# Heads phase: reordering the event timeline around the output normalisation, the weight loads and stores, and the start-up waits

A Trainium2 kernel in raw Bass, reviewed for correctness before it was run.

## The reference

~~~python
import jax, jax.numpy as jnp
from jax import lax
import numpy as np
D_MODEL = 1024
BATCH = 1
SEQ = 512
DEPTH = 1
DEC_BATCH = 1
DEC_SEQ = 1024
PAST_LEN = 128
MIX_WIDTH = D_MODEL
FNET_WIDTH = MIX_WIDTH // 2
FNET_GROUPS = 4
FNET_GROUP_DIM = FNET_WIDTH // FNET_GROUPS
HGRN_WIDTH = MIX_WIDTH - FNET_WIDTH
HGRN_HEADS = 4
HGRN_DK = 128
HGRN_DV = HGRN_WIDTH // HGRN_HEADS
QK_WIDTH = HGRN_HEADS * HGRN_DK
V_WIDTH = HGRN_HEADS * HGRN_DV
IN_WIDTH = FNET_WIDTH + 3 * QK_WIDTH + 2 * V_WIDTH
CHUNK = 64
N_EXPERTS = 16
EC_CAPACITY_FACTOR = 2
D_FF_EXPERT = 2 * D_MODEL
RMS_EPS = 1e-6
kernel_name = "fnet_hgrn2_expert_choice_hybrid_encoder"
def rms_norm(x, w):
    xf = x.astype(jnp.float32)
    y = xf * lax.rsqrt(jnp.mean(xf * xf, axis=-1, keepdims=True) + RMS_EPS)
    return (y * w.astype(jnp.float32)).astype(x.dtype)
def lower_bounds(lb_param):
    p = jax.nn.softmax(lb_param.astype(jnp.float32), axis=0)
    return jnp.maximum(jnp.cumsum(p, axis=0) - p[0:1], 0.0)
def hgrn2_gates(z, lb):
    zf = z.astype(jnp.float32)
    k = (1.0 - lb) * jax.nn.sigmoid(-zf)
    logf = jnp.logaddexp(jnp.log(lb), jnp.log1p(-lb) + jax.nn.log_sigmoid(zf))
    shape = z.shape[:2] + (HGRN_HEADS, HGRN_DK)
    return k.reshape(shape), logf.reshape(shape)
def chunked_gated_recurrence(q, k, v, logf):
    bsz, seq, nh, dk = q.shape
    dv = v.shape[-1]
    n_chunks = seq // CHUNK
    def to_chunks(a):
        return a.reshape(bsz, n_chunks, CHUNK, nh, a.shape[-1]).transpose(1, 0, 3, 2, 4)
    qc, kc, vc, gc = to_chunks(q), to_chunks(k), to_chunks(v), to_chunks(logf)
    causal_in_chunk = jnp.tril(jnp.ones((CHUNK, CHUNK), dtype=bool))[None, None, :, :, None]
    def step(state, inp):
        qb, kb, vb, gb = inp
        b = jnp.cumsum(gb, axis=2)
        diff = b[:, :, :, None, :] - b[:, :, None, :, :]
        decay = jnp.exp(jnp.where(causal_in_chunk, diff, -jnp.inf))
        scores = jnp.einsum("bhtd,bhsd,bhtsd->bhts", qb, kb, decay)
        o = (jnp.einsum("bhts,bhsv->bhtv", scores, vb)
             + jnp.einsum("bhtd,bhdv->bhtv", qb * jnp.exp(b), state))
        b_last = b[:, :, -1]
        state = (jnp.exp(b_last)[..., None] * state
                 + jnp.einsum("bhsd,bhsv->bhdv", kb * jnp.exp(b_last[:, :, None] - b), vb))
        return state, o
    state0 = jnp.zeros((bsz, nh, dk, dv), jnp.float32)
    _, oc = lax.scan(step, state0, (qc, kc, vc, gc))
    return oc.transpose(1, 0, 3, 2, 4).reshape(bsz, seq, nh, dv)
def hybrid_mixer(h, w_in, w_fnet, lb_f, lb_b, out_norm, w_out):
    bsz, seq, _ = h.shape
    proj = h @ w_in
    cuts = np.cumsum([FNET_WIDTH, QK_WIDTH, QK_WIDTH, QK_WIDTH, V_WIDTH]).tolist()
    u, q, zf, zb, iv, g = jnp.split(proj, cuts, axis=-1)
    ug = u.reshape(bsz, seq, FNET_GROUPS, FNET_GROUP_DIM).astype(jnp.float32)
    mixed = jnp.fft.fft2(ug, axes=(1, 3), norm="ortho").real.astype(h.dtype)
    y_fourier = jnp.einsum("blgc,gcd->blgd", mixed, w_fnet).reshape(bsz, seq, FNET_WIDTH)
    qh = jax.nn.silu(q).reshape(bsz, seq, HGRN_HEADS, HGRN_DK)
    vh = iv.reshape(bsz, seq, HGRN_HEADS, HGRN_DV)
    k_f, logf_f = hgrn2_gates(zf, lb_f)
    k_b, logf_b = hgrn2_gates(zb, lb_b)
    o_fwd = chunked_gated_recurrence(qh, k_f, vh, logf_f)
    o_bwd = jnp.flip(chunked_gated_recurrence(jnp.flip(qh, 1), jnp.flip(k_b, 1),
                                              jnp.flip(vh, 1), jnp.flip(logf_b, 1)), 1)
    gate = jax.nn.silu(g.reshape(bsz, seq, HGRN_HEADS, HGRN_DV).astype(jnp.float32))
    y_rec = (rms_norm(o_fwd + o_bwd, out_norm) * gate).astype(h.dtype).reshape(bsz, seq, V_WIDTH)
    return jnp.concatenate([y_fourier, y_rec], axis=-1) @ w_out
def expert_choice_ffn(h, w_router, w_gate, w_up, w_down):
    bsz, seq, d = h.shape
    n_tok = bsz * seq
    cap = EC_CAPACITY_FACTOR * n_tok // N_EXPERTS
    xt = h.reshape(n_tok, d)
    affinity = jax.nn.softmax((xt @ w_router).astype(jnp.float32), axis=-1)
    g, idx = lax.top_k(affinity.T, cap)
    xe = xt[idx]
    he = jax.nn.silu(jnp.einsum("ecd,edf->ecf", xe, w_gate)) * jnp.einsum("ecd,edf->ecf", xe, w_up)
    ye = (jnp.einsum("ecf,efd->ecd", he, w_down) * g[..., None]).astype(xt.dtype)
    out = jnp.zeros_like(xt).at[idx.reshape(-1)].add(ye.reshape(-1, d))
    return out.reshape(bsz, seq, d)
def encoder_trunk(x, lb_f_all, lb_b_all, norm_mix, w_in, w_fnet, hgrn_out_norm, w_out,
                  norm_ffn, w_router, w_gate, w_up, w_down, norm_final):
    for layer in range(DEPTH):
        h = rms_norm(x, norm_mix[layer])
        x = x + hybrid_mixer(h, w_in[layer], w_fnet[layer], lb_f_all[layer], lb_b_all[layer],
                             hgrn_out_norm[layer], w_out[layer])
        h = rms_norm(x, norm_ffn[layer])
        x = x + expert_choice_ffn(h, w_router[layer], w_gate[layer], w_up[layer], w_down[layer])
    return rms_norm(x, norm_final)
def setup_inputs(seed: int = 0) -> dict:
    key = jax.random.key(seed)
    ks = jax.random.split(key, 15)
    f32 = jnp.float32
    def dense(k, shape, fan_in):
        return jax.random.normal(k, shape, f32) * fan_in ** -0.5
    def gain(k, shape):
        return 1.0 + 0.02 * jax.random.normal(k, shape, f32)
    return {
        "x_prompt": jax.random.normal(ks[0], (BATCH, SEQ, D_MODEL), f32),
        "x_sample": jax.random.normal(ks[1], (DEC_BATCH, DEC_SEQ, D_MODEL), f32),
        "norm_mix": gain(ks[2], (DEPTH, D_MODEL)),
        "w_in": dense(ks[3], (DEPTH, D_MODEL, IN_WIDTH), D_MODEL),
        "w_fnet": dense(ks[4], (DEPTH, FNET_GROUPS, FNET_GROUP_DIM, FNET_GROUP_DIM), FNET_GROUP_DIM),
        "lb_fwd": 1.0 + 0.1 * jax.random.normal(ks[5], (DEPTH, QK_WIDTH), f32),
        "lb_bwd": 1.0 + 0.1 * jax.random.normal(ks[6], (DEPTH, QK_WIDTH), f32),
        "hgrn_out_norm": gain(ks[7], (DEPTH, HGRN_DV)),
        "w_out": dense(ks[8], (DEPTH, MIX_WIDTH, D_MODEL), MIX_WIDTH),
        "norm_ffn": gain(ks[9], (DEPTH, D_MODEL)),
        "w_router": dense(ks[10], (DEPTH, D_MODEL, N_EXPERTS), D_MODEL),
        "w_gate": dense(ks[11], (DEPTH, N_EXPERTS, D_MODEL, D_FF_EXPERT), D_MODEL),
        "w_up": dense(ks[12], (DEPTH, N_EXPERTS, D_MODEL, D_FF_EXPERT), D_MODEL),
        "w_down": dense(ks[13], (DEPTH, N_EXPERTS, D_FF_EXPERT, D_MODEL), D_FF_EXPERT),
        "norm_final": gain(ks[14], (D_MODEL,)),
    }
def reference(x_prompt, x_sample, norm_mix, w_in, w_fnet, lb_fwd, lb_bwd, hgrn_out_norm, w_out,
              norm_ffn, w_router, w_gate, w_up, w_down, norm_final):
    lb_f_all = lower_bounds(lb_fwd)
    lb_b_all = lower_bounds(lb_bwd)
    y_prompt = encoder_trunk(x_prompt, lb_f_all, lb_b_all, norm_mix, w_in, w_fnet, hgrn_out_norm, w_out,
                             norm_ffn, w_router, w_gate, w_up, w_down, norm_final)
    y_sample = encoder_trunk(x_sample, lb_f_all, lb_b_all, norm_mix, w_in, w_fnet, hgrn_out_norm, w_out,
                             norm_ffn, w_router, w_gate, w_up, w_down, norm_final)
    return (y_prompt, y_sample)
_drawn_inputs = setup_inputs
def setup_inputs(seed=0):
    import zlib
    import numpy as np
    out = dict(_drawn_inputs(seed))
    spreads = {}
    factors = {'norm_mix': 3.246, 'hgrn_out_norm': 5.335, 'norm_ffn': 3.715, 'norm_final': 2.872}
    for name, (base, spread) in spreads.items():
        noise = np.random.default_rng([zlib.crc32(name.encode()), seed]).standard_normal(out[name].shape)
        drawn = base * np.exp(spread * noise) if base else spread * noise
        out[name] = __import__('jax').numpy.asarray(drawn.astype(out[name].dtype))
    for name, factor in factors.items():
        out[name] = (out[name] * factor).astype(out[name].dtype)
    return out
~~~

## The kernel before

This version passed the check below.

Parts that the change does not touch are left out, as marked.

~~~python
from contextlib import ExitStack
import concourse.bass as bass
from concourse import mybir
import itertools
import numpy as np
F32 = mybir.dt.float32
F32R = mybir.dt.float32r
U32 = mybir.dt.uint32
U8 = mybir.dt.uint8
ALU = mybir.AluOpType
ACT = mybir.ActivationFunctionType
AX_X = mybir.AxisListType.X
P = 128
D = 1024
KT = D // P
BLK = 512
SEQS = ((0, 512), (512, 1024))
NT = 1536
NB = NT // BLK
TT = NT // P
CH = 4
HEADS = 4
GROUPS = 4
LEVELS = 7
EPS = 1e-6
HEAD_SRC = (4, 5, 1, 2, 3)
NJ = len(HEAD_SRC)
W_HALVES = 2 * (NJ * HEADS + GROUPS)
FIRST_HEAD = 2 * NJ
NE = 16
FF = 2048
CAP_S, CAP_P = 128, 64
CAP = CAP_S + CAP_P
ROWS, PROMPT_ROW = 48, 32
S_SLOTS, P_SLOTS = CAP_S // 8, CAP_P // 8
LISTS = ((0, 4, 0), (4, 4, 32), (8, 2, 64), (10, 2, 96))
LIST_ROWS = 96 + NE
PAUSES = ((0, 0, 0),) * 8 + ((2, 2, 1),) * 3 + ((1, 0, 0),)
CHUNKS = 12
# ... lines 40 to 49 left out
class HeadWeights:
    def __init__(self, nc, sb, sem, w_heads):
        self.nc, self.w_heads = nc, w_heads
        self.raw = sb("w_raw", [P, 2, KT // 2, P])
        self.hi = sb("w_hi", [P, NJ, KT, P], F32R)
        self.lo = sb("w_lo", [P, NJ, KT, P], F32R)
        self.loaded = [sem(f"w_loaded{i}") for i in range(2)]
        self.hi_done, self.lo_done = sem("w_hi_done"), sem("w_lo_done")
    def half(self, w, m):
        return w[:, m // 2 % NJ, (m % 2) * (KT // 2):(m % 2 + 1) * (KT // 2)]
    def load(self, sp, m):
        if m >= 2:
            sp.wait_ge(self.lo_done, m - 1)
        h, j = m // (2 * NJ), m // 2 % NJ
        src = self.w_heads[h, :, HEAD_SRC[j]] if h < HEADS else self.w_heads[j, :, 0]
        sp.dma_start(self.raw[:, m % 2], src[:, (m % 2) * (KT // 2):(m % 2 + 1) * (KT // 2), :]).then_inc(self.loaded[m % 2], 16)
    def high(self, act, m):
# ... lines 67 to 72 left out
def input_norm_phase(nc, x_dram, norm_mix, identity, weights, hT_hi, hT_lo):
    with ExitStack() as ctx:
        sb = lambda n, s, dt=F32: ctx.enter_context(nc.sbuf_tensor(n, s, dt))
        sem = lambda n: ctx.enter_context(nc.semaphore(n))
        R = 4
# ... lines 78 to 83 left out
        rms = sb("x_rms", [P, TT])
        rstd = sb("x_rstd", [P, TT])
        eps = sb("eps_a", [P, 1])
        banks = [ctx.enter_context(nc.psum_tensor(f"xT_bank{i}", [P, 4, P], F32)) for i in range(4)]
        x_loaded = [sem(f"x_loaded{i}") for i in range(R)]
        const_loaded, eps_set = sem("const_loaded_a"), sem("eps_set_a")
        squared, rooted, inverted, h_ready = sem("x_squared"), sem("x_rooted"), sem("x_inverted"), sem("h_ready")
        transposed, hi_done, lo_done = sem("h_transposed"), sem("h_hi_done"), sem("h_lo_done")
        with nc.Block() as block:
            @block.sync
            def _(sp):
                sp.dma_start(ident[:], identity).then_inc(const_loaded, 16)
                sp.dma_start(nm[:], norm_mix.partition_broadcast(P)).then_inc(const_loaded, 16)
                for t in range(TT):
                    if t >= R:
# ... lines 99 to 101 left out
                    if t >= 3:
                        weights.load(sp, t - 3)
                for m in range(TT - 3, FIRST_HEAD):
                    weights.load(sp, m)
            @block.gpsimd
            def _(pool):
                for m in range(FIRST_HEAD):
                    weights.low(pool, m)
            @block.scalar
            def _(act):
# ... lines 112 to 121 left out
                for t in range(TT):
                    if t + 1 < TT:
                        statistics(t + 1)
                    if 2 <= t < FIRST_HEAD + 2:
                        weights.high(act, t - 2)
                    for b in range(2):
                        act.wait_ge(transposed, 2 * t + b + 1)
# ... lines 129 to 131 left out
            def _(dve):
                nc.vector.memset(eps[:], EPS).then_inc(eps_set, 1)
                dve.wait_ge(const_loaded, 32)
                def rows(t):
                    dve.wait_ge(rooted, t + 1)
                    nc.vector.reciprocal(rstd[:, t:t + 1], rms[:, t:t + 1]).then_inc(inverted, 1)
                    dve.wait_ge(inverted, t + 1)
                    if t >= 2:
                        dve.wait_ge(transposed, 2 * (t - 1))
                    nc.vector.scalar_tensor_tensor(out=h[:, t % 2], in0=x[:, t % R], scalar=rstd[:, t:t + 1],
                                                   in1=nm[:], op0=ALU.mult, op1=ALU.mult).then_inc(h_ready, 1)
                rows(0)
# ... lines 144 to 152 left out
            def _(pe):
                pe.wait_ge(const_loaded, 32)
                for t in range(TT):
                    pe.wait_ge(h_ready, t + 1)
# ... lines 157 to 164 left out
def heads_phase(nc, weights, lb_params, out_norm, identity, masks, hT_hi, hT_lo, y_dram, u_dram):
    with ExitStack() as ctx:
        sb = lambda n, s, dt=F32: ctx.enter_context(nc.sbuf_tensor(n, s, dt))
        pb = lambda n, s: ctx.enter_context(nc.psum_tensor(n, s, F32))
        sem = lambda n: ctx.enter_context(nc.semaphore(n))
        V, G, Q, ZF, ZB = range(NJ)
        KF, QB, QF, KB = range(4)
        w_hi, w_lo = weights.hi, weights.lo
        kq = [sb(f"kq{b}", [P, 4, BLK]) for b in range(NB)]
        decay = [sb(f"decay{l}", [P, 2, BLK >> l]) for l in range(LEVELS)]
# ... lines 175 to 179 left out
        NG = 5
# ... lines 181 to 188 left out
        onorm = sb("onorm", [P, 1])
        lb = sb("lb", [P, 2, HEADS])
        one_less_lb = sb("one_less_lb", [P, 2, HEADS])
        lbw = sb("lb_work", [P, 4, 2, HEADS])
        rms = sb("o_rms", [P, 2, CH])
        rstd = sb("o_rstd", [P, 2, CH])
        eps = sb("eps_b", [P, 1])
        o_acc = [pb(f"o_acc{b}", [P, CH, P]) for b in range(NB)]
        BANKS = 5
        bank = [pb(f"bank{i}", [P, CH, P]) for i in range(BANKS)]
        PJ, SC, MS = (0, 1), (2, 3), 4
        def proj(n, j):
            return [("begin", n, j), ("proj", n, j)]
        NN = HEADS * NB
        stream = []
        for n in range(NN):
            stream += proj(n, V) + [("begin", n, G), ("vt", n), ("proj", n, G)]
            stream += [e for j in (Q, ZF, ZB) for e in proj(n, j)]
        stream += [e for g in range(GROUPS) for b in range(NB) for e in proj(NN + b, g)]
        to_gate = []
        def take_halves(count):
            taken = []
            while stream and (count or stream[0][0] == "vt"):
                count -= stream[0][0] != "vt"
                taken.append(stream.pop(0))
                if taken[-1][0] == "proj":
                    to_gate.append(("gates",) + taken[-1][1:])
            return taken
        def take_gates():
            taken = to_gate[:]
            del to_gate[:]
            return taken
        LEAD = 3
        FILL, LAST_FILL = (1, 1, 1, 1, 1, 2, 2, 1), (2, 2, 2, 2, 1, 1, 1, 0)
        timeline = []
        for j in range(NJ):
            timeline += take_halves(2) + take_gates()
        timeline += take_halves(LEAD)
        after = []
        for n in range(NN + 1):
            at_slot = [[] for _ in range(11)]
            if n >= 1 and n % NB != 2:
                h = (n - 1) // NB
                blocks = [0] if n % NB == 1 else [1, 2]
                chunks = [(b, c) for b in blocks for c in range(CH)]
                steps = len(chunks) - 1
                turns = [chunks, chunks[::-1]]
                for i in range(0, steps, 2):
                    pair = range(i, min(i + 2, steps))
                    s = 1 + i // 2
                    at_slot[s] += [("update", h, d, k, turns[d][k]) for k in pair for d in range(2)]
                    at_slot[s + 1] += [("inter", h, d, k, turns[d][k + 1]) for k in pair for d in range(2)]
                f = 2 + (steps - 1) // 2
                at_slot[f] += [("square", h, b) for b in blocks]
                at_slot[f + 1] += [("ss", h, blocks[0])]
                at_slot[f + 2] += [("bc", h, b) for b in blocks]
                at_slot[f + 3] += [("out", h, b) for b in blocks]
            at_slot[0] += after
            after = []
            for s in range(8):
                if n < NN:
                    timeline.append(("level", n, s))
                if s == 0 and n >= 1:
                    timeline += [("u", n - 1, 0), ("u", n - 1, 1)]
                timeline += at_slot[s] + take_gates()
                timeline += take_halves(FILL[s] if n < NN else LAST_FILL[s])
            after = at_slot[8] + at_slot[9] + at_slot[10]
            if n < NN:
                timeline += [("intra", n), ("kt", n, 0), ("kt", n, 1)]
        timeline += take_halves(len(stream)) + after + take_gates()
        fill_of, fills, turn = {}, [0] * BANKS, {PJ: 0, SC: 0}
        for ev in timeline:
            if ev[0] == "proj" or ev[0] == "level":
                ring = PJ if ev[0] == "proj" else SC
                i = ring[turn[ring] % 2]
                turn[ring] += 1
            elif ev[0] in ("kt", "u") and ev[2] == 1 or ev[0] == "bc" and ev[2] == 2:
                i = SC[turn[SC] % 2]
                turn[SC] += 1
            elif ev[0] in ("vt", "kt", "u", "ss", "bc"):
                i = MS
            else:
                continue
            fill_of[ev] = (i, fills[i])
            fills[i] += 1
        order = {kind: {ev: i for i, ev in enumerate(e for e in timeline if e[0] == kind)}
                 for kind in ("update", "inter", "square", "ss", "bc")}
        order_of_dir = [{ev: i for i, ev in enumerate(e for e in timeline if e[0] == "update" and e[2] == d)}
                        for d in range(2)]
        inter_of_dir = [{ev: i for i, ev in enumerate(e for e in timeline if e[0] == "inter" and e[2] == d)}
                        for d in range(2)]
        last_inter = {}
        seen = [0, 0]
        for ev in timeline:
            if ev[0] == "inter":
                seen[ev[2]] += 1
                last_inter[(ev[1], 0 if ev[4][0] == 0 else 1)] = tuple(seen)
        const_loaded, const_set = sem("const_loaded_b"), sem("const_set_b")
        mask_loaded = sem("mask_loaded")
        lb_step, lb_exp = sem("lb_step"), sem("lb_exp")
        bank_filled = [sem(f"bank_filled{i}") for i in range(BANKS)]
        bank_read = [sem(f"bank_read{i}") for i in range(BANKS)]
# ... lines 291 to 310 left out
        def k_tok_unused(eng, ev, d):
            past = timeline[:timeline.index(ev)]
            for kind in ("u", "ss"):
                users = [e for e in past if e[0] == kind and (e[2] == d if kind == "u" else d == 0 or e[2] == 1)]
# ... lines 315 to 318 left out
            full = kq[b][:].ap[0][0]
            return bass.AP(kq[b][:].tensor, left * BLK + first,
                           [(full, P), (2 * half, count // (2 * half)), ((right - left) * BLK + half, 2), (1, half)])
        with nc.Block() as block:
            @block.sync
            def _(sp):
                sp.dma_start(ident[:], identity).then_inc(const_loaded, 16)
                sp.dma_start(onorm[:], out_norm).then_inc(const_loaded, 16)
                sp.dma_start(lb[:], lb_params).then_inc(const_loaded, 16)
                stores = iter([("bc",) + ev[1:] for ev in timeline if ev[0] == "out"])
                def store(ev):
                    _, h, b = ev
                    was_read(sp, ev)
                    sp.dma_start(y_dram[h, :, b * BLK:(b + 1) * BLK], gate[:, (NB * h + b) % NG])\
                        .then_inc(y_stored[(NB * h + b) % NG], 16)
                for h in range(HEADS):
                    for m in range(max(h * 2 * NJ, FIRST_HEAD), (h + 1) * 2 * NJ):
                        weights.load(sp, m)
                    if h >= 1:
                        for _ in range(NB):
                            store(next(stores))
                for m in range(HEADS * 2 * NJ, W_HALVES):
                    weights.load(sp, m)
                for ev in stores:
                    store(ev)
                for i in range(NG):
                    sp.wait_ge(y_stored[i], 16 * len([n for n in range(NN) if n % NG == i]))
            @block.gpsimd
            def _(pool):
                pool.dma_start(mask[:], masks).then_inc(mask_loaded, 16)
                nc.gpsimd.memset(ones[:], 1.0).then_inc(const_set, 1)
                nc.gpsimd.memset(eps[:], EPS).then_inc(const_set, 1)
                for m in range(FIRST_HEAD, W_HALVES):
                    weights.low(pool, m)
                projections = [ev for ev in timeline if ev[0] == "proj"]
                for i, (_, n, g) in enumerate(projections):
                    if n >= NN:
                        pool.wait_ge(sig_ready, i + 1)
                        pool.dma_start(u_dram[g, :, (n - NN) * BLK:(n - NN + 1) * BLK], sig[:, i % 2]).then_inc(u_stored, 16)
                        pool.wait_ge(u_stored, 16 * (i - NN * NJ + 1))
                        pool.sem_inc(sig_used[i % 2], 1)
            @block.scalar
            def _(act):
# ... lines 362 to 369 left out
                def split_weights(h, j):
                    if 2 * (h * NJ + j) < W_HALVES:
                        for f in range(2):
                            weights.high(act, (h * NJ + j) * 2 + f)
                def gather_keys(n, level):
                    if level == 0:
                        act.wait_ge(kq_made, n + 1)
                    else:
                        act.wait_ge(kq_up, n * LEVELS + level)
                        filled(act, ("level", n, level))
                    if level == 0 and n >= 1:
                        filled(act, ("level", n - 1, LEVELS))
                    half = 1 << level
                    nc.scalar.copy(keys[:].rearrange("p (n two h) -> p n two h", two=2, h=half),
                                   halves(n % NB, KF, KB, level, 0, BLK)).then_inc(keys_ready, 1)
                act.wait_ge(lb_step, 1)
                nc.scalar.activation(lbw[:, 1], lbw[:, 0], ACT.Exp).then_inc(lb_exp, 1)
                act.wait_ge(const_set, 2)
                for ev in timeline:
                    kind = ev[0]
                    if kind == "proj":
                        _, n, j = ev
                        i = fill_of[ev][0]
                        x = bank[i][:].rearrange("p c t -> p (c t)")
                        out = take_sig()
                        filled(act, ev)
                        if j == V or n >= NN:
                            nc.scalar.copy(out, x).then_inc(sig_ready, 1)
                            act.wait_ge(sig_ready, n_sig)
                            act.sem_inc(bank_read[i], 1)
                        elif j in (G, Q):
                            nc.scalar.activation(out, x, ACT.Sigmoid).then_inc(sig_ready, 1)
                        else:
                            nc.scalar.activation(out, x, ACT.Sigmoid, scale=-1.0).then_inc(sig_ready, 1)
                            act.wait_ge(sig_ready, n_sig)
                            act.sem_inc(bank_read[i], 1)
# ... lines 406 to 449 left out
            def _(dve):
# ... lines 451 to 457 left out
                def sig_in(ev):
# ... lines 459 to 462 left out
                    return sig[:, i % 2], sig_used[i % 2]
                dve.wait_ge(const_loaded, 48)
                dve.wait_ge(mask_loaded, 16)
                nc.vector.tensor_tensor(lbw[:, 0], lb[:], lb[:], ALU.subtract).then_inc(lb_step, 1)
                dve.wait_ge(lb_exp, 1)
                step(nc.vector.reciprocal(lbw[:, 2], lbw[:, 1]))
                step(nc.vector.tensor_tensor(lbw[:, 3], lbw[:, 1], lbw[:, 2], ALU.mult))
                step(nc.vector.tensor_tensor(lbw[:, 0], lbw[:, 3], lbw[:, 3], ALU.subtract))
                step(nc.vector.tensor_scalar(lbw[:, 1], lbw[:, 0], 0.0, None, ALU.max))
                step(nc.vector.tensor_scalar(one_less_lb[:], lbw[:, 1], -1.0, 1.0, ALU.mult, ALU.add))
                for ev in timeline:
                    kind = ev[0]
                    if kind == "gates":
                        _, n, j = ev
                        h, b = n // NB, n % NB
                        i = fill_of[("proj", n, j)][0]
                        x = bank[i][:].rearrange("p c t -> p (c t)")
                        if j == V or n >= NN:
                            n_sig += 1
                        elif j == G:
# ... lines 483 to 546 left out
                        if i == 0:
                            ins = nc.vector.tensor_copy(state[:, d, done % 2], row)
                        else:
                            dve.wait_ge(state_ready[d], done)
                            ins = nc.vector.scalar_tensor_tensor(
                                out=state[:, d, done % 2], in0=state[:, d, (done - 1) % 2],
                                scalar=chunk_decay[:, b, d, c:c + 1], in1=row, op0=ALU.mult, op1=ALU.add)
                        ins.then_inc(state_ready[d], 1)
                    elif kind == "square":
                        _, h, b = ev
                        m = order["square"][ev]
                        g = gate[:, (NB * h + b) % NG]
                        dve.wait_ge(squared, m + 1)
                        nc.vector.scalar_tensor_tensor(out=g, in0=o_acc[b][:].rearrange("p c t -> p (c t)"),
                                                       scalar=onorm[:], in1=g, op0=ALU.mult, op1=ALU.mult).then_inc(weighed, 1)
                    elif kind == "bc" and ev[2] < 2:
                        _, h, b = ev
                        count = 1 + (b > 0)
                        was_read(dve, ("ss", h, b))
                        nc.vector.reciprocal(rstd[:, 0:count], rms[:, 0:count]).then_inc(rstd_ready, 1)
                    elif kind == "out":
                        _, h, b = ev
                        i = fill_of[("bc", h, b)][0]
                        g = gate[:, (NB * h + b) % NG]
                        dve.wait_ge(weighed, order["bc"][("bc", h, b)] + 1)
                        filled(dve, ("bc", h, b))
                        nc.vector.tensor_tensor(g, g, bank[i][:].rearrange("p c t -> p (c t)"), ALU.mult)\
                            .then_inc(bank_read[i], 1)
            @block.tensor
            def _(pe):
                n_sig = 0
                pe.wait_ge(const_loaded, 48)
                pe.wait_ge(const_set, 2)
                v_sig = {}
                for ev in timeline:
                    kind = ev[0]
                    if kind == "begin":
                        i, m = fill_of[("proj",) + ev[1:]]
                    elif ev in fill_of:
                        i, m = fill_of[ev]
                    if kind == "begin" or kind in ("level", "vt", "kt", "u", "ss", "bc"):
                        if m:
                            pe.wait_ge(bank_read[i], m)
                    if kind in ("begin", "proj"):
                        _, n, j = ev
                        h, b = n // NB, n % NB
                        if kind == "begin":
                            if j == V:
                                v_sig[n] = n_sig
                            n_sig += 1
                        if b == 0:
                            pe.wait_ge(weights.lo_done, 2 * (h * NJ + j) + 2)
                        cols = slice(b * BLK, (b + 1) * BLK)
                        out = bank[i][:].rearrange("p c t -> p (c t)")
                        for k in range(KT // 2) if kind == "begin" else range(KT // 2, KT):
                            last = three_products(nc, out, w_hi[:, j, k], w_lo[:, j, k], hT_hi[:, k, cols],
                                                  hT_lo[:, k, cols], k == 0, k == KT - 1)
                        if kind == "proj":
                            last.then_inc(bank_filled[i], 1)
                    elif kind == "vt":
                        n = ev[1]
                        s = v_sig[n]
                        pe.wait_ge(sig_ready, s + 1)
                        for c in range(CH):
                            last = nc.tensor.transpose(bank[i][:, c], sig[:, s % 2, c * P:(c + 1) * P], ident[:])
                        last.then_inc(bank_filled[i], 1)
                        pe.wait_ge(bank_filled[i], m + 1)
                        pe.sem_inc(sig_used[s % 2], 1)
                    elif kind == "level":
                        _, n, s = ev
                        b = n % NB
                        if s == 0:
                            pe.wait_ge(q_ready, n + 1)
                        else:
                            pe.wait_ge(keys_ready, n * LEVELS + s)
                        for c in range(CH):
                            if s == 0:
                                k, qs = k_sum[:, c * P:(c + 1) * P], q[:, c * P:(c + 1) * P]
# ... lines 625 to 663 left out
                    elif kind == "ss":
                        _, h, first = ev
                        blocks = (0,) if first == 0 else (1, 2)
                        pe.wait_ge(squared, order["square"][("square", h, blocks[-1])] + 1)
                        for k, b in enumerate(blocks):
                            for c in range(CH):
                                last = nc.tensor.matmul(bank[i][:, 0, k * CH + c:k * CH + c + 1], k_tok[:, k, c], ones[:],
                                                        start=(k == 0 and c == 0), stop=(b == blocks[-1] and c == CH - 1),
                                                        skip_group_check=True)
                        last.then_inc(bank_filled[i], 1)
                    elif kind == "bc":
                        _, h, b = ev
                        pe.wait_ge(rstd_ready, order["ss"][("ss", h, min(b, 1))] + 1)
                        for c in range(CH):
                            last = nc.tensor.matmul(bank[i][:, c], rstd[:, b // 2, c:c + 1].to_broadcast([P, P]), ident[:],
                                                    start=(c == 0), stop=(c == CH - 1), skip_group_check=True)
                        last.then_inc(bank_filled[i], 1)
def fourier_phase(nc, u_dram, w_fnet, channel_dft, tables, w_out, hT_hi, hT_lo, u_space, wo_hi, wo_lo,
                  y_dram):
    NTAB = sum((n // BLK) * (n // 2 // P) * 2 for _, n in SEQS)
    HALF_TILES = TT // 2
    with ExitStack() as ctx:
        sb = lambda n, s, dt=F32: ctx.enter_context(nc.sbuf_tensor(n, s, dt))
        sem = lambda n: ctx.enter_context(nc.semaphore(n))
# ... lines 688 to 693 left out
        RT = 4
        tab = sb("tab", [P, RT, 2, BLK], F32R)
        out = sb("f_out", [P, 4, BLK])
        banks = [ctx.enter_context(nc.psum_tensor(f"f_bank{i}", [P, BLK], F32)) for i in range(8)]
        p_hi = hT_hi[:].rearrange("p k (a n) -> p (k a) n", n=BLK).rearrange("p (t g) n -> p t g n", g=2)
        p_lo = hT_lo[:].rearrange("p k (a n) -> p (k a) n", n=BLK).rearrange("p (t g) n -> p t g n", g=2)
        const_loaded = sem("const_loaded_c")
        u_loaded = [sem(f"u_loaded{g}") for g in range(GROUPS)]
        m_filled, m_ready = sem("m_filled"), sem("m_ready")
# ... lines 703 to 713 left out
        FOLDS = 6 * len(SEQS)
        with nc.Block() as block:
            @block.sync
            def _(sp):
                sp.dma_start(wf[:], w_fnet).then_inc(const_loaded, 16)
                sp.dma_start(dft[:], channel_dft).then_inc(const_loaded, 16)
                for g in range(GROUPS):
                    sp.dma_start(uT[:, g], u_dram[g]).then_inc(u_loaded[g], 16)
# ... lines 722 to 783 left out
            def _(pe):
                pe.wait_ge(const_loaded, 32)
                for g in range(GROUPS):
                    if g >= 2:
# ... lines 788 to 833 left out
def take_best(then, nc, table, best, where, first, slot):
    rows = slice(LISTS[first][2], LISTS[first + 1][2] + NE)
    at, t = slice(8 * slot, 8 * slot + 8), table[rows, list_cols(first)]
    then(nc.vector.max(best[rows, at], t))
    then(nc.vector.max_index(where[rows, at], best[rows, at], t))
    then(nc.vector.match_replace(t, best[rows, at], t, -2.0))
def merge_lists(then, nc, best, where, first, count, rows, merged, spare):
# ... lines 841 to 846 left out
    then(nc.vector.tensor_tensor(is_first, top, later_top, ALU.is_ge))
    then(nc.vector.tensor_tensor(top, top, later_top, ALU.max))
    then(nc.vector.tensor_tensor(at, at, later_at, ALU.subtract))
    then(nc.vector.tensor_tensor(at, at, is_first, ALU.mult))
    then(nc.vector.tensor_tensor(at, at, later_at, ALU.add))
def output_phase(nc, x_dram, norm_ffn, w_router, identity, y_dram, acc, h_dram, routing, big_hi, big_lo, wo_hi, wo_lo):
    with ExitStack() as ctx:
        sb = lambda n, s, dt=F32: ctx.enter_context(nc.sbuf_tensor(n, s, dt))
        sem = lambda n: ctx.enter_context(nc.semaphore(n))
        pb = lambda n, s: ctx.enter_context(nc.psum_tensor(n, s, F32))
# ... lines 857 to 860 left out
        ORDER = list(range(CH, TT)) + list(range(CH))
        S_TILES = TT - CH
        RR = 4
# ... lines 864 to 877 left out
        SS, RMS, RSTD, NMAX, SUM, RSUM = range(6)
        pieces = [(k, t // CH) for t in ORDER[::CH] for k in range(KT)]
        const_loaded, set_up = sem("const_loaded_d"), sem("set_up_d")
        raw_loaded = [sem(f"raw_loaded_d{i}") for i in range(RR)]
        hi_done, lo_done = sem("hi_done_d"), sem("lo_done_d")
# ... lines 883 to 889 left out
        step = sem("dve_step_d")
        later_pieces = lambda t: range(min(KT + 3 * t, len(pieces)), min(KT + 3 * t + 3, len(pieces)))
        aff_turned, aff_copied = sem("aff_turned"), sem("aff_copied")
        turned_after = {first + tiles: i for i, (first, tiles, _) in enumerate(LISTS) if first + tiles < TT}
        xcols = lambda k, b: (slice(None), k, slice(b * BLK, (b + 1) * BLK))
        with nc.Block() as block:
# ... lines 896 to 903 left out
            def _(pool):
# ... lines 905 to 908 left out
                nc.gpsimd.memset(eps[:], EPS).then_inc(set_up, 1)
                pool.dma_start(ident[:], identity).then_inc(const_loaded, 16)
                pool.dma_start(nf[:], norm_ffn.partition_broadcast(P)).then_inc(const_loaded, 16)
                pool.dma_start(wr[:], w_router.rearrange("(k p) e -> p k e", p=P)).then_inc(const_loaded, 16)
                for t in range(TT + 1):
                    if t < TT:
# ... lines 915 to 931 left out
            def _(act):
# ... lines 933 to 938 left out
                for t in range(TT):
# ... lines 940 to 953 left out
                    if t >= 1:
                        act.wait_ge(soft, t)
                    nc.scalar.activation(ex[:], lg[:], ACT.Exp, bias=stat[:, NMAX, t:t + 1],
                                         accum_out=stat[:, SUM, t:t + 1]).then_inc(exped, 1)
            @block.vector
            def _(dve):
# ... lines 960 to 983 left out
                dve.wait_ge(set_up, 7)
                dve.wait_ge(const_loaded, 48)
                for t in range(TT):
                    split(later_pieces(t))
# ... lines 988 to 1015 left out
                    sample_rounds(PAUSES[t][2])
                list_ready(len(LISTS) - 1)
            @block.tensor
            def _(pe):
# ... lines 1020 to 1042 left out
                for f in range(2):
                    product(0, f, range(KT))
                pe.wait_ge(const_loaded, 48)
                for t in range(TT):
                    if t + 1 < TT:
# ... lines 1048 to 1065 left out
                    last.then_inc(routed, 1)
                turn_affinities(len(LISTS) - 1)
def experts_phase(nc, weights, identity, norm_final, h_dram, acc, outs, routing, big_hi, big_lo):
    with ExitStack() as ctx:
        sb = lambda n, s, dt=F32: ctx.enter_context(nc.sbuf_tensor(n, s, dt))
        sem = lambda n: ctx.enter_context(nc.semaphore(n))
        pb = lambda n, s: ctx.enter_context(nc.psum_tensor(n, s, F32))
        RAW, RING, TB = 3, 3, 4
        FT = FF // P
        FB = FF // BLK
        GROUPS_E = 2 * FB + 2
        TURNS = 2 * FB + KT // 2
        STEPS_E = 2 * FB + 2
        FIRST = KT // 2
# ... lines 1080 to 1086 left out
        HALF = BLK // 2
# ... lines 1088 to 1094 left out
        FIRST_HALF, SECOND_HALF = slice(0, CAP_P), slice(CAP_P, 2 * CAP_P)
# ... lines 1096 to 1100 left out
        tb = [pb(f"etb{i}", [P, 2, CAP]) for i in range(TB)]
        const_loaded = sem("const_loaded_f")
        raw_loaded = [sem(f"ew_loaded{i}") for i in range(RAW)]
        hi_done = sem("ew_hi_done")
# ... lines 1105 to 1118 left out
        LAST = NE - 1
        nw = sb("norm_final_rows", [P, D])
        eps = sb("eps_f", [P, 1])
        ss, rms, rstd = sb("r_sumsq", [P, TT]), sb("r_rms", [P, TT]), sb("r_rstd", [P, TT])
        end_ss, end_bias = sb("end_sumsq", [P, 3]), sb("end_bias", [P, 2])
        end_rms, end_rstd = sb("end_rms", [P, 2]), sb("end_rstd", [P, 2])
# ... lines 1125 to 1135 left out
        S_HI, P_BOTH, S_LO = slice(0, P), slice(P, 2 * P), slice(2 * P, 3 * P)
# ... lines 1137 to 1144 left out
        with nc.Block() as block:
            @block.sync
            def _(sp):
                sp.dma_start(ident[:], identity).then_inc(const_loaded, 16)
                with sp.Fori(0, NE) as e:
                    for c in range(CHUNKS):
                        sp.wait_ge(lo_done, e * CHUNKS + c + 1)
                        sp.dma_start(raw[:, c % RAW], weights[e, c]).then_inc(raw_loaded[c % RAW], 16)
                sp.dma_start(nw[:], norm_final.partition_broadcast(P)).then_inc(nw_loaded, 16)
                sp.wait_ge(scattered, LAST * 32)
# ... lines 1155 to 1328 left out
            def _(dve):
# ... lines 1330 to 1333 left out
                def scale(tiles):
                    for t in tiles:
                        dve.wait_ge(rooted, t + 1)
                        nc.vector.reciprocal(rstd[:, t:t + 1], rms[:, t:t + 1]).then_inc(inverted, 1)
                        dve.wait_ge(inverted, t + 1)
                        nc.vector.scalar_tensor_tensor(out=row_tile(t), in0=row_tile(t), scalar=rstd[:, t:t + 1], in1=nw[:],
                                                       op0=ALU.mult, op1=ALU.mult).then_inc(scaled, 1)
                def end_sums(e, i, then):
# ... lines 1342 to 1459 left out
            def _(pe):
# ... lines 1461 to 1487 left out
                pe.sem_inc(chunk_done, RING)
                pe.wait_ge(const_loaded, 16)
                pe.wait_ge(chosen, 2)
                for i, rows in enumerate((chosen_gate, chosen_token)):
# ... lines 1492 to 1516 left out
def encoder(nc, x, norm_mix, w_heads, w_fnet, lb_params, out_norm, w_out, norm_ffn, w_router, expert_weights,
            norm_final, identity, masks, channel_dft, tables, out_prompt, out_sample):
    y_dram = nc.dram_tensor("mixer_y", (KT, P, NT), F32, kind="Internal").ap()
    u_dram = nc.dram_tensor("fnet_u", (GROUPS, P, NT), F32, kind="Internal").ap()
    acc = nc.dram_tensor("residual", (NT, D), F32, kind="Internal").ap()
    h_dram = nc.dram_tensor("ffn_in", (NT, D), F32, kind="Internal").ap()
    with ExitStack() as ctx:
        sb = lambda n, s, dt=F32: ctx.enter_context(nc.sbuf_tensor(n, s, dt))
        big_hi = sb("big_hi", [P, KT, NT], F32R)
        big_lo = sb("big_lo", [P, KT, NT], F32R)
        with ExitStack() as held:
            weights = HeadWeights(nc, lambda n, s, dt=F32: held.enter_context(nc.sbuf_tensor(n, s, dt)),
                                  lambda n: held.enter_context(nc.semaphore(n)), w_heads)
            input_norm_phase(nc, x, norm_mix, identity, weights, big_hi, big_lo)
            heads_phase(nc, weights, lb_params, out_norm, identity, masks, big_hi, big_lo, y_dram[GROUPS:], u_dram)
        routing = (sb("table", [P, D]), sb("best", [LIST_ROWS, CAP_S]), sb("where", [LIST_ROWS, CAP_S], U32),
                   sb("token_of", [P, NE, 2], U32), sb("gate_of", [P, NE, 2]))
        with nc.sbuf_tensor("u_space", [P, 2 * KT, D], F32) as u_space:
            pass
        with nc.sbuf_tensor("wo_hi", [P, KT, D], F32R) as wo_hi, nc.sbuf_tensor("wo_lo", [P, KT, D], F32R) as wo_lo:
# ... lines 1537 to 1561 left out
def kernel(**inputs):
# ... lines 1563 to 1587 left out
    args = [nc.dram_tensor(f"in_{n}", v.shape, mybir.dt.from_np(v.dtype), kind="ExternalInput").ap()
            for n, v in arrays.items()]
    args += [nc.dram_tensor(f"out_{n}", (length, D), F32, kind="ExternalOutput").ap()
# ... lines 1591 to 1595 left out
~~~

## The change

The change shortens stalls in the recurrent-heads phase. The reciprocal of the output norm becomes its own `rstd` event, and the broadcast matmuls and final multiply move to the end of the same slot, after that slot's projection halves, so nothing carries over into the next block through `after`. The sync engine loads the first two weight halves of the next head before it waits for the previous head's stores. The start-up waits on TensorE and ScalarE move to later events, so the first projection starts at once.

~~~diff
--- before.py
+++ after.py
@@ -218,16 +218,15 @@
             taken = to_gate[:]
             del to_gate[:]
             return taken
         LEAD = 3
-        FILL, LAST_FILL = (1, 1, 1, 1, 1, 2, 2, 1), (2, 2, 2, 2, 1, 1, 1, 0)
+        FILL, LAST_FILL = (1, 1, 1, 1, 1, 2, 2, 1), (2, 2, 2, 1, 1, 1, 1, 1)
         timeline = []
         for j in range(NJ):
             timeline += take_halves(2) + take_gates()
         timeline += take_halves(LEAD)
-        after = []
         for n in range(NN + 1):
-            at_slot = [[] for _ in range(11)]
+            at_slot, at_end = ([[] for _ in range(8)] for _ in range(2))
             if n >= 1 and n % NB != 2:
                 h = (n - 1) // NB
                 blocks = [0] if n % NB == 1 else [1, 2]
                 chunks = [(b, c) for b in blocks for c in range(CH)]
@@ -240,23 +239,20 @@
                     at_slot[s + 1] += [("inter", h, d, k, turns[d][k + 1]) for k in pair for d in range(2)]
                 f = 2 + (steps - 1) // 2
                 at_slot[f] += [("square", h, b) for b in blocks]
                 at_slot[f + 1] += [("ss", h, blocks[0])]
-                at_slot[f + 2] += [("bc", h, b) for b in blocks]
-                at_slot[f + 3] += [("out", h, b) for b in blocks]
-            at_slot[0] += after
-            after = []
+                at_slot[f + 2] += [("rstd", h, blocks[0])]
+                at_end[f + 2] += [(kind, h, b) for kind in ("bc", "out") for b in blocks]
             for s in range(8):
                 if n < NN:
                     timeline.append(("level", n, s))
                 if s == 0 and n >= 1:
                     timeline += [("u", n - 1, 0), ("u", n - 1, 1)]
                 timeline += at_slot[s] + take_gates()
-                timeline += take_halves(FILL[s] if n < NN else LAST_FILL[s])
-            after = at_slot[8] + at_slot[9] + at_slot[10]
+                timeline += take_halves(FILL[s] if n < NN else LAST_FILL[s]) + at_end[s]
             if n < NN:
                 timeline += [("intra", n), ("kt", n, 0), ("kt", n, 1)]
-        timeline += take_halves(len(stream)) + after + take_gates()
+        timeline += take_halves(len(stream)) + take_gates()
         fill_of, fills, turn = {}, [0] * BANKS, {PJ: 0, SC: 0}
         for ev in timeline:
             if ev[0] == "proj" or ev[0] == "level":
                 ring = PJ if ev[0] == "proj" else SC
@@ -330,16 +326,13 @@
                     _, h, b = ev
                     was_read(sp, ev)
                     sp.dma_start(y_dram[h, :, b * BLK:(b + 1) * BLK], gate[:, (NB * h + b) % NG])\
                         .then_inc(y_stored[(NB * h + b) % NG], 16)
-                for h in range(HEADS):
-                    for m in range(max(h * 2 * NJ, FIRST_HEAD), (h + 1) * 2 * NJ):
-                        weights.load(sp, m)
-                    if h >= 1:
+                for m in range(FIRST_HEAD, W_HALVES):
+                    weights.load(sp, m)
+                    if m % (2 * NJ) == 1 and m > 2 * NJ + 1:
                         for _ in range(NB):
                             store(next(stores))
-                for m in range(HEADS * 2 * NJ, W_HALVES):
-                    weights.load(sp, m)
                 for ev in stores:
                     store(ev)
                 for i in range(NG):
                     sp.wait_ge(y_stored[i], 16 * len([n for n in range(NN) if n % NG == i]))
@@ -381,13 +374,14 @@
                         filled(act, ("level", n - 1, LEVELS))
                     half = 1 << level
                     nc.scalar.copy(keys[:].rearrange("p (n two h) -> p n two h", two=2, h=half),
                                    halves(n % NB, KF, KB, level, 0, BLK)).then_inc(keys_ready, 1)
-                act.wait_ge(lb_step, 1)
-                nc.scalar.activation(lbw[:, 1], lbw[:, 0], ACT.Exp).then_inc(lb_exp, 1)
-                act.wait_ge(const_set, 2)
                 for ev in timeline:
                     kind = ev[0]
+                    if ev == ("proj", 0, G):
+                        act.wait_ge(lb_step, 1)
+                        nc.scalar.activation(lbw[:, 1], lbw[:, 0], ACT.Exp).then_inc(lb_exp, 1)
+                        act.wait_ge(const_set, 2)
                     if kind == "proj":
                         _, n, j = ev
                         i = fill_of[ev][0]
                         x = bank[i][:].rearrange("p c t -> p (c t)")
@@ -558,9 +552,9 @@
                         g = gate[:, (NB * h + b) % NG]
                         dve.wait_ge(squared, m + 1)
                         nc.vector.scalar_tensor_tensor(out=g, in0=o_acc[b][:].rearrange("p c t -> p (c t)"),
                                                        scalar=onorm[:], in1=g, op0=ALU.mult, op1=ALU.mult).then_inc(weighed, 1)
-                    elif kind == "bc" and ev[2] < 2:
+                    elif kind == "rstd":
                         _, h, b = ev
                         count = 1 + (b > 0)
                         was_read(dve, ("ss", h, b))
                         nc.vector.reciprocal(rstd[:, 0:count], rms[:, 0:count]).then_inc(rstd_ready, 1)
@@ -574,10 +568,8 @@
                             .then_inc(bank_read[i], 1)
             @block.tensor
             def _(pe):
                 n_sig = 0
-                pe.wait_ge(const_loaded, 48)
-                pe.wait_ge(const_set, 2)
                 v_sig = {}
                 for ev in timeline:
                     kind = ev[0]
                     if kind == "begin":
@@ -605,8 +597,11 @@
                             last.then_inc(bank_filled[i], 1)
                     elif kind == "vt":
                         n = ev[1]
                         s = v_sig[n]
+                        if n == 0:
+                            pe.wait_ge(const_loaded, 48)
+                            pe.wait_ge(const_set, 2)
                         pe.wait_ge(sig_ready, s + 1)
                         for c in range(CH):
                             last = nc.tensor.transpose(bank[i][:, c], sig[:, s % 2, c * P:(c + 1) * P], ident[:])
                         last.then_inc(bank_filled[i], 1)
~~~

## The check

The check is the build for the chip, then a run in the instruction-level simulator with its race detector on. The run must end, and the outputs must be finite and agree with the reference within bounds. The ways it can end:

A. it passes
B. a data race: two accesses to the same memory (SBUF, PSUM or DRAM) that nothing orders, a PSUM bank conflict among them
C. a semaphore race: a wait that different increments can meet, or an increment or clear that is not ordered with a wait and can change what the wait sees
D. deadlock or hang: instructions wait on each other for ever, whether the build finds the cycle, the simulator stops, or the run times out
E. NaN or inf turns up in an output or on the way
F. wrong values: finite, but they differ from the reference by more than the check allows
G. a read of memory that was never written or still holds another tile's data, or an access out of bounds
H. the build refuses the kernel: no space, an operand or instruction that the hardware rules do not allow, or a check of the builder such as low-precision accumulation
I. the chip stops the program with an error

## The review, before the run

**Slot arithmetic.** With `blocks=[0]` there are 3 steps and `f=3`: square is in slot 3, ss in 4, rstd in 5, and bc/out in `at_end[5]`. With `[1,2]` there are 7 steps and `f=5`: square is in slot 5 after the last `inter`, ss in 6, rstd in 7, and bc/out in `at_end[7]`. The eight-entry lists are never overrun.

The stream holds 12·10+24 = 144 halves. The start takes 13, twelve blocks take 10 each, and the new `LAST_FILL` sums to 11, so nothing is lost. The last `gates` event falls into the final `take_gates()`.

**Event kinds.** `rstd` reaches `else: continue` in the bank assignment and matches nothing in the visible TensorE code. The DVE branch keeps the same `count` and the same `was_read(dve, ("ss", h, b))`. The reciprocal precedes bc in the timeline, and PE waits on `rstd_ready`. DVE's `out` waits for the bc fill before any later reciprocal, so `rstd` is not overwritten while PE reads it. The `bc` and `square` orders still agree, so the `weighed` count holds.

**Least trusted: bank order at the end of blocks 3, 6 and 9.** The order on MS was ss, bc1, vt, kt0 and is now ss, vt, bc1, kt0. DVE now blocks in `out` before `intra`.
- bc1 needs vt read. In the old order vt waited for bc1's read, which DVE performed later at `out`. A DVE read of vt at its own event would therefore have hung the passing version, so ScalarE most likely reads it. The handler is omitted.
- ScalarE reaches vt5 after `proj(5,V)`, whose weight split for head 2 probably follows it. That split needs halves 20 and 21, which are now loaded before head 0's stores, so it does not depend on `out`.
- bc2 takes the SC bank last used by level 6, because level 7 is in the other. DVE should have read level 6 by its level 7 event. The old version shows DVE does not need level(n+1,0) at its own event, which suggests a lag of one. Only a level 6 read postponed to `intra` would hang.

**Sync-engine order.** Stores follow m = 21, 31 and 41, three each, with three left over: 12 in all.
- Load 21 needs `lo_done>=20`, which follows `proj(2,ZB)` in block 1.
- Load 22 waits for `out(0,2)` at the end of block 3. The first consumer is `begin(6,G)` at the end of block 4, with the split after `proj(5,G)` in block 4 slot 0. There is no cycle.
- The same spacing holds for 32, and for the split of 42.
- `raw[:, m % 2]` remains guarded by `lo_done >= m-1`.

**Gate ring, NG=5.** Block 5's gate reuses (0,0), stored after m=21. Block 8 reuses (1,0), stored after load 31, which needs only low 29 from block 4. Block 11 reuses (2,0), after load 41. Each store can be issued before its reuse.

**Start-up.** Before vt0 PE runs only `begin/proj V` and `begin G`, which need weights and hT. The ident and ones waits sit before vt0's transpose. ScalarE's first event is a plain copy; Exp and the eps wait come at `("proj", 0, G)`. DVE waits on `lb_exp`, and ScalarE reaches it needing only PE's work up to vt0 and `lb_step`. The old code also had no wait on the input phase's hT split, so the block boundary must order it.

**Semaphores and PSUM.** Every MS and SC refill still waits on `bank_read[i] >= m`, so increments from ScalarE and DVE stay serial. The store's `was_read` count is still that of the `out` multiply.

**Numerics and shapes.** Operands and operations are unchanged.

Chances: A 86%, B 2%, C 2%, D 7%, E 0.5%, F 1%, G 0.5%, H 1%, I 0%.

Forecast: A

## The result

The version passed the check. It also gave the right result on a Trainium2 chip.

## An earlier try

An earlier version of this change deadlocked:

~~~text
DeadlockException: Deadlock detected!
simulate(): machine quiescent with 22 timeline(s) still parked — deadlock:
  core 0 I-1041: parked on SemWait { wait: SyncWait { sync_type: semaphore, id: 100, ant_name: Some("w_loaded0"), wait_mode: sem_ge_imm, wait_value: Some(176), wait_reg: None }, receive_overhead_ns: 8 }
  core 0 I-1043: parked on DeviceAcquire { device: Engine { engine: Activation, component: WAIT_STAGE }, role: OTHER, parts: DeviceParts { mask: 65535, mode: 0 } }
  core 0 I-1046: parked on DeviceAcquire { device: Engine { engine: Activation, component: WAIT_STAGE }, role: OTHER, parts: DeviceParts { mask: 65535, mode: 0 } }
  core 0 I-2128: parked on SemWait { wait: SyncWait { sync_type: semaphore, id: 124, ant_name: Some("bank_filled2"), wait_mode: sem_ge_imm, wait_value: Some(22), wait_reg: None }, receive_overhead_ns: 7 }
  core 0 I-2129: parked on DeviceAcquire { device: Engine { engine: DVE, component: WAIT_STAGE }, role: OTHER, parts: DeviceParts { mask: 65535, mode: 0 } }
  core 0 I-2131: parked on DeviceAcquire { device: Engine { engine: DVE, component: WAIT_STAGE }, role: OTHER, parts: DeviceParts { mask: 65535, mode: 0 } }
[cut]
~~~

From that version to this one:

~~~diff
--- before.py
+++ after.py
@@ -213,54 +213,51 @@
                 taken.append(stream.pop(0))
                 if taken[-1][0] == "proj":
                     to_gate.append(("gates",) + taken[-1][1:])
             return taken
         def take_gates():
             taken = to_gate[:]
             del to_gate[:]
             return taken
         LEAD = 3
-        FILL, LAST_FILL = (1, 1, 1, 1, 1, 2, 2, 1), (2, 2, 2, 2, 1, 1, 1, 0)
+        FILL, LAST_FILL = (1, 1, 1, 1, 1, 2, 2, 1), (2, 2, 2, 1, 1, 1, 1, 1)
         timeline = []
         for j in range(NJ):
             timeline += take_halves(2) + take_gates()
         timeline += take_halves(LEAD)
-        later = [[] for _ in range(8)]
         for n in range(NN + 1):
-            at_slot = later + [[] for _ in range(8)]
+            at_slot, at_end = ([[] for _ in range(8)] for _ in range(2))
             if n >= 1 and n % NB != 2:
                 h = (n - 1) // NB
                 blocks = [0] if n % NB == 1 else [1, 2]
                 chunks = [(b, c) for b in blocks for c in range(CH)]
                 steps = len(chunks) - 1
                 turns = [chunks, chunks[::-1]]
                 for i in range(0, steps, 2):
                     pair = range(i, min(i + 2, steps))
                     s = 1 + i // 2
                     at_slot[s] += [("update", h, d, k, turns[d][k]) for k in pair for d in range(2)]
                     at_slot[s + 1] += [("inter", h, d, k, turns[d][k + 1]) for k in pair for d in range(2)]
                 f = 2 + (steps - 1) // 2
                 at_slot[f] += [("square", h, b) for b in blocks]
                 at_slot[f + 1] += [("ss", h, blocks[0])]
                 at_slot[f + 2] += [("rstd", h, blocks[0])]
-                at_slot[f + 3] += [("bc", h, b) for b in blocks]
-                at_slot[f + 4] += [("out", h, b) for b in blocks]
+                at_end[f + 2] += [(kind, h, b) for kind in ("bc", "out") for b in blocks]
             for s in range(8):
                 if n < NN:
                     timeline.append(("level", n, s))
                 if s == 0 and n >= 1:
                     timeline += [("u", n - 1, 0), ("u", n - 1, 1)]
                 timeline += at_slot[s] + take_gates()
-                timeline += take_halves(FILL[s] if n < NN else LAST_FILL[s])
-            later = at_slot[8:]
+                timeline += take_halves(FILL[s] if n < NN else LAST_FILL[s]) + at_end[s]
             if n < NN:
                 timeline += [("intra", n), ("kt", n, 0), ("kt", n, 1)]
-        timeline += take_halves(len(stream)) + [ev for events in later for ev in events] + take_gates()
+        timeline += take_halves(len(stream)) + take_gates()
         fill_of, fills, turn = {}, [0] * BANKS, {PJ: 0, SC: 0}
         for ev in timeline:
             if ev[0] == "proj" or ev[0] == "level":
                 ring = PJ if ev[0] == "proj" else SC
                 i = ring[turn[ring] % 2]
                 turn[ring] += 1
             elif ev[0] in ("kt", "u") and ev[2] == 1 or ev[0] == "bc" and ev[2] == 2:
                 i = SC[turn[SC] % 2]
                 turn[SC] += 1
@@ -324,26 +321,23 @@
                 sp.dma_start(ident[:], identity).then_inc(const_loaded, 16)
                 sp.dma_start(onorm[:], out_norm).then_inc(const_loaded, 16)
                 sp.dma_start(lb[:], lb_params).then_inc(const_loaded, 16)
                 stores = iter([("bc",) + ev[1:] for ev in timeline if ev[0] == "out"])
                 def store(ev):
                     _, h, b = ev
                     was_read(sp, ev)
                     sp.dma_start(y_dram[h, :, b * BLK:(b + 1) * BLK], gate[:, (NB * h + b) % NG])\
                         .then_inc(y_stored[(NB * h + b) % NG], 16)
-                for h in range(HEADS):
-                    for m in range(max(h * 2 * NJ, FIRST_HEAD), (h + 1) * 2 * NJ):
-                        weights.load(sp, m)
-                    if h >= 1:
+                for m in range(FIRST_HEAD, W_HALVES):
+                    weights.load(sp, m)
+                    if m % (2 * NJ) == 1 and m > 2 * NJ + 1:
                         for _ in range(NB):
                             store(next(stores))
-                for m in range(HEADS * 2 * NJ, W_HALVES):
-                    weights.load(sp, m)
                 for ev in stores:
                     store(ev)
                 for i in range(NG):
                     sp.wait_ge(y_stored[i], 16 * len([n for n in range(NN) if n % NG == i]))
             @block.gpsimd
             def _(pool):
                 pool.dma_start(mask[:], masks).then_inc(mask_loaded, 16)
                 nc.gpsimd.memset(ones[:], 1.0).then_inc(const_set, 1)
                 nc.gpsimd.memset(eps[:], EPS).then_inc(const_set, 1)
~~~

## Which parts matter

Each of these was run through the same check:

- the change without its part at lines 222 to 222 (from `FILL, LAST_FILL = (1, 1, 1, 1, 1, 2, 2, 1), (2, 2, 2, 2, 1, 1, 1, 0)`) of the kernel before: passed the check
- the change without its part at lines 334 to 390 (from `for h in range(HEADS):`) of the kernel before: deadlocked ("DeadlockException: Deadlock detected! / simulate(): machine quiescent with 20 timeline(s) still parked — deadlock: /   core 0 I-1041: parked on SemWait { wait: SyncWait { sync_type: semaphore, id: 100, ant_name: Some("w_loaded0"), wait_mode: sem_ge_imm, wait_value: Some(176), wait_reg: None }, receive_overhead_ns: 8 }")
- the change without its part at lines 578 to 609 (from `pe.wait_ge(const_loaded, 48)`) of the kernel before: passed the check

## Why

**Where a cycle can form.** The risk lies at the end of blocks 3, 6 and 9, between ScalarE's weight split, the sync engine's queue and the late `bc`/`out` events. Counting halves fixes the order. Iteration 3 starts with 43 halves taken, so slot 6 takes `begin(5,V)` and `proj(5,V)`, and slot 7 takes `begin(5,G)` and `vt(5)`. Head 0's `bc` for blocks 1 and 2, which stood before slot 7's halves, now stands after them with `out` behind it, through `+ at_end[s]`.

On bank `MS` the fills run ss, vt(5), bc1. PE issues bc1 only after `pe.wait_ge(bank_read[i], m)`, which here means that vt(5) was read. The reader's code is left out. It cannot be DVE at its own vt event: in the passing version vt(5) came after bc1 on that bank, and DVE freed bc1 only at a later `out`. ScalarE is what remains likely.

**Why the load order is needed.** The split of halves 20 and 21 overwrites the weights that `proj(5,V)` uses last, so it can follow only that event. The old sync code issued loads up to m=19, then head 0's three stores, then load 20.

With the new timeline that gives a ring:
- ScalarE at the split waits for load 20.
- On the sync queue load 20 stands behind the store of block 2, which waits for DVE's `out(0,2)`.
- `out` waits for `bc`.
- bc1 waits for vt(5) to be read, which ScalarE does after the split.

Two runs support this. The change without the part at lines 334 to 390 deadlocked with `w_loaded0` at 176, and so did the earlier try. Even halves 0 to 20 are eleven loads, and 11·16 = 176, so half 20 is the missing one.

In the earlier try DVE was parked on `bank_filled2` at 22. Counting the `SC` turns gives turn 42, which is `level(4,1)`. There it stands before `out` in slot 1, so DVE could not reach the `out` that the store needed.

**Why this version is free.** `if m % (2 * NJ) == 1 and m > 2 * NJ + 1` places the stores after loads 21, 31 and 41. Load 21 needs only `lo_done` 20, whose last split follows `proj(2,ZB)` in iteration 1. ScalarE can therefore pass both halves of the split and reach vt(5).

Load 22 does sit behind the stores. Its split follows `proj(5,G)` in iteration 4 slot 0, after `out(0,2)` in the timeline, so no ring closes. Heads 1 and 2 repeat this with 30 and 40. A test for remainder 0 would leave half 21 behind the stores, and the second half of the split would close the same ring (not run).

**The other parts.** Both `LAST_FILL` tuples sum to 11, exactly the halves left after 13 + 120 of 144. The run with the old tuple passed, so correctness does not rest on it.

The PE start-up waits precede the first transpose, the first use of `ident`; before that PE runs only V's two halves and `begin(0,G)`. Keeping them at the top also passed.

The `rstd` event keeps `was_read(dve, ("ss", h, b))`, and PE's `bc` still waits on `rstd_ready`. Operands and operations are unchanged.

**Not settled.** The part at 334 to 390 also holds ScalarE's moved `Exp`, so the two were not separated. That part acts at block 0 and cannot account for a missing load 20. PE's parked instruction falls in the cut text, so the vt(5) link is inferred.

## On a chip

This version gave the right result on a Trainium2 chip, so little is left open for these inputs. By the Trainium skill's PSUM page, `has_written` bits persist from earlier kernels, and two engines on one bank and quadrant at the same time raise an error or give wrong data. The kernel relies on the `start` flags and on waits such as `bank_read`/`bank_filled` for both, and one correct run does not cover every timing.

## The review in hindsight

The forecast was right, and it came from the right place. The deciding step was to write out the new order on `MS`, ss, vt, bc1, kt0, and then to note that the split "needs halves 20 and 21, which are now loaded before head 0's stores, so it does not depend on `out`". Both deadlocking runs stop at load 20, which is that dependence. The inference that ScalarE reads vt, drawn from the old version having passed, also fits the runs.

One small gap remains. The review relies on the sync-engine reorder for the split, but does not say that the new timeline requires it. Putting the old load order under the new timeline would have shown the ring and made the remaining doubt smaller.

## What to carry to other kernels

When an event moves later in a shared timeline, recheck every in-order queue whose entries wait for it, directly or through other events, DMA queues included. Here stores that waited for a late event stood ahead of a load that another engine needed before that event could happen, and the run deadlocked until that load and its second half went first. Count the semaphore value in a deadlock report back to its transfer: 176 at 16 each named the eleventh even half. A passing earlier version can also show that an engine does not read a buffer at a given event, even where that code cannot be seen.
